# A change to a kernel

A Trainium2 kernel in raw Bass. Each change is traced through the code before it is run; then its result is given, and at the end why.

## The inputs

From the reference program:

~~~python
D_MODEL = 1024
BATCH = 1
SEQ = 512
DEPTH = 2
DEC_BATCH = 8
DEC_SEQ = 4
PAST_LEN = 256
PAGE_SIZE = 128
HEAD_DIM = 64
ROPE_THETA = 10000.0
A_HEADS = 8
A_KV_HEADS = 2
IDX_HEADS = 4
IDX_DIM = 64
A_TOPK_MAX = 256
A_WIDTH = A_HEADS * HEAD_DIM
B_WIDTH = D_MODEL // 2
CONV_W = 3
C_HEADS = 16
C_KV_HEADS = 4
C_WIDTH = C_HEADS * HEAD_DIM
CMP_BLOCK = 32
CMP_STRIDE = 16
SLC_BLOCK = 64
SLC_TOPN = 16
WINDOW = 512
D_FF = ((8 * D_MODEL + 3 * 256 - 1) // (3 * 256)) * 256
LN_EPS = 1e-5
ALPHA = (2 * DEPTH) ** 0.25
BETA = (8 * DEPTH) ** -0.25
Q_BLOCK = 128
N_AB = (DEPTH + 1) // 2
N_C = DEPTH // 2
AB_SIZES = (A_WIDTH, A_KV_HEADS * HEAD_DIM, A_KV_HEADS * HEAD_DIM, IDX_HEADS * IDX_DIM, IDX_DIM, IDX_HEADS,
            B_WIDTH, B_WIDTH, B_WIDTH)
AB_IN = sum(AB_SIZES)
AB_SPLITS = tuple(int(s) for s in np.cumsum(AB_SIZES)[:-1])
C_SIZES = (C_WIDTH,) + (C_KV_HEADS * HEAD_DIM,) * 6 + (3 * C_HEADS,)
C_IN = sum(C_SIZES)
F32 = jnp.float32
~~~

The reference program's inputs, by name, type and shape:

~~~text
x_prompt: float32 [1, 512, 1024]
x_sample: float32 [8, 4, 1024]
cache_a_k: float32 [1, 20, 128, 2, 64]
cache_a_v: float32 [1, 20, 128, 2, 64]
cache_a_ik: float32 [1, 20, 128, 64]
state_b_conv: float32 [1, 8, 2, 512]
cache_c_cmp_k: float32 [1, 20, 128, 4, 64]
cache_c_cmp_v: float32 [1, 20, 128, 4, 64]
cache_c_slc_k: float32 [1, 20, 128, 4, 64]
cache_c_slc_v: float32 [1, 20, 128, 4, 64]
state_c_win_k: float32 [1, 8, 256, 4, 64]
state_c_win_v: float32 [1, 8, 256, 4, 64]
page_table: int32 [8, 2]
ab_w_in: float32 [1, 1024, 2628]
ab_conv_w: float32 [1, 3, 512]
ab_w_out: float32 [1, 1024, 1024]
c_w_in: float32 [1, 1024, 2608]
c_cmp_pe_k: float32 [1, 32, 64]
c_cmp_w1_k: float32 [1, 32, 64, 64]
c_cmp_w2_k: float32 [1, 64, 64]
c_cmp_pe_v: float32 [1, 32, 64]
c_cmp_w1_v: float32 [1, 32, 64, 64]
c_cmp_w2_v: float32 [1, 64, 64]
c_w_out: float32 [1, 1024, 1024]
ffn_w_gate: float32 [2, 1024, 2816]
ffn_w_up: float32 [2, 1024, 2816]
ffn_w_down: float32 [2, 2816, 1024]
ln1_g: float32 [2, 1024]
ln1_b: float32 [2, 1024]
ln2_g: float32 [2, 1024]
ln2_b: float32 [2, 1024]
~~~

## The kernel

This version passes the check below. Parts that the changes do not touch are left out, as marked.

~~~python
from contextlib import ExitStack
import numpy as np
import concourse.bass as bass
from concourse import mybir
ALU = mybir.AluOpType
ACT = mybir.ActivationFunctionType
AX_X = mybir.AxisListType.X
F32 = mybir.dt.float32
F32R = mybir.dt.float32r
BF16 = mybir.dt.bfloat16
I32 = mybir.dt.int32
P = 128
D = 1024
KT = D // P
SEQ = 512
NB = SEQ // P
DEC_B = 8
DEC_T = 4
PAST = 256
PAGE = 128
NPAGE = PAST // PAGE
TS = DEC_B * DEC_T
T = SEQ + TS
HALF = T // 2
HD = 64
# ... lines 26 to 28 left out
TOPK_P = 128
# ... lines 30 to 36 left out
SCALE = HD ** -0.5
BIG = 1e30
TAKEN = -2.0 ** 127
NEW = PAST + TS
A_Q, A_K, A_V, A_IQ, A_IK, A_IW, A_GB, A_GC, A_H = 0, 512, 640, 768, 1024, 1088, 1092, 1604, 2116
# ... lines 42 to 46 left out
    cos, sin = np.cos(ang), np.sin(ang)
    parts = {}
    parts["ident"] = np.eye(P)
    parts["cos"] = np.tile(cos, (4, 1))
# ... lines 51 to 73 left out
    at, n = {}, 0
    for name, a in parts.items():
        at[name] = (n, n + a.shape[1])
        n += a.shape[1]
    return np.concatenate([a.astype(np.float32) for a in parts.values()], 1), at
CONST, AT = constants()
# ... lines 80 to 83 left out
    c.nc, c.dram = nc, dram
    c.n_stage = 0
    sb = lambda n, s, d=F32: ctx.enter_context(nc.sbuf_tensor(n, s, d))
# ... lines 87 to 93 left out
    c.x_sum, c.sq_sum, c.shift = (sb(n, [P, T]) for n in ("x_sum", "sq_sum", "shift"))
    c.eps = sb("eps", [P, 1])
    c.x_hi = sb("x_hi", [P, KT, T], F32R)
    c.x_lo = sb("x_lo", [P, KT, T], F32R)
    c.ln_gb = sb("ln_gb", [P, 4, 2, KT])
    c.w_raw = sb("w_raw", [P, 2, KCH, P])
    c.w_hi = sb("w_hi", [P, 2, KCH, P], F32R)
    c.w_lo = sb("w_lo", [P, 2, KCH, P], F32R)
    c.ps = ctx.enter_context(nc.psum_tensor("ps", [P, 8, 512], F32))
# ... lines 103 to 107 left out
    def sem(signal):
        c.sems.append(c.nc.alloc_semaphore(name=f"{tag}_{signal}"))
        return c.sems[-1]
# ... lines 111 to 115 left out
def halves(ap):
    return ap.rearrange("p (h n) -> p h n", h=2)
def load_unit(c, sp, slot, pieces, raw_in):
    for place, src in pieces:
        sp.dma_start(place(c.w_raw[:, slot]), src).then_inc(raw_in, 16)
class Ahead:
    def __init__(self, c, sem, units, scale=1.0):
        self.c, self.units, self.scale = c, units, scale
        self.raw_in = [sem("ahead_raw0"), sem("ahead_raw1")]
        self.hi_made = sem("ahead_hi")
# ... lines 126 to 132 left out
    def split_hi(self, act, slot):
        self.wait_raw(act, slot)
        split_hi(self.c, act, slot, self.units[slot][1], self.scale).then_inc(self.hi_made, 1)
    def split_lo(self, dve, slot):
        dve.wait_ge(self.hi_made, slot + 1)
        split_lo(self.c, dve, slot, self.units[slot][1], self.scale)
# ... lines 139 to 150 left out
        first = products(0, k)
# ... lines 152 to 156 left out
def pe_unit(c, pe, slot, kt, k0, x_hi, x_lo, bank, start, stop):
    halves_of = [(c.ps[:, bank + h, 0:HALF], slice(h * HALF, (h + 1) * HALF)) for h in range(2)]
    for k in range(kt):
        first, end = start and k == 0, stop and k == kt - 1
        for out, cols in halves_of:
            pe.matmul(out, c.w_hi[:, slot, k, :], x_hi[:, k0 + k, cols], start=first, stop=False)
        for out, cols in halves_of:
            pe.matmul(out, c.w_hi[:, slot, k, :], x_lo[:, k0 + k, cols], start=False, stop=False)
        for out, cols in halves_of:
            last = pe.matmul(out, c.w_lo[:, slot, k, :], x_hi[:, k0 + k, cols], start=False, stop=end)
    return last
def split_hi(c, act, slot, kt, scale=1.0):
    return act.activation(c.w_hi[:, slot, 0:kt, :], c.w_raw[:, slot, 0:kt, :], ACT.Copy, scale=scale)
def split_lo(c, dve, slot, kt, scale=1.0):
    if scale != 1.0:
        return dve.scalar_tensor_tensor(c.w_lo[:, slot, 0:kt, :], c.w_raw[:, slot, 0:kt, :], scale,
                                        c.w_hi[:, slot, 0:kt, :].bitcast(F32), ALU.mult, ALU.subtract)
    return dve.tensor_tensor(c.w_lo[:, slot, 0:kt, :], c.w_raw[:, slot, 0:kt, :],
                             c.w_hi[:, slot, 0:kt, :].bitcast(F32), ALU.subtract)
# ... lines 176 to 185 left out
    def __init__(self, c, sem, tmp):
        self.c = c
        self.x_nat = tmp.enter_context(c.nc.sbuf_tensor("x_nat", [P, NB + 1, D], F32))
        self.ln_nat = tmp.enter_context(c.nc.sbuf_tensor("ln_nat", [64, P], F32))
        self.ident_in, self.const_in, self.ln_in, self.turned, self.evac, self.hi, self.ln_t, self.ln_e = (sem(s) for s in
            ("ident_in", "const_in", "ln_in", "turned", "evac", "x_hi_set", "ln_turned", "ln_evac"))
        self.lo = [sem("x_lo_set_dve"), sem("x_lo_set_pool")]
        self.x_in = [sem(f"x_in{i}") for i in range(KT // 2)]
# ... lines 194 to 205 left out
    def pe(self, pe):
        c = self.c
        pe.wait_ge(self.ident_in, 16)
        for k in range(KT):
            pe.wait_ge(self.x_in[k // 2], 32)
            if k >= 3:
                pe.wait_ge(self.evac, k - 2)
            b0 = 2 + 2 * (k % 3)
            for b in range(NB):
                pe.transpose(c.ps[:, b0, b * P:(b + 1) * P], self.x_nat[:, b, k * P:(k + 1) * P], c.k("ident"))
            pe.transpose(c.ps[:, b0 + 1, 0:TS], self.x_nat[0:TS, NB, k * P:(k + 1) * P],
                         c.k("ident")[0:TS, 0:TS]).then_inc(self.turned, 1)
# ... lines 218 to 242 left out
    def act(self, act, split):
        for k in range(KT):
            act.wait_ge(self.evac, k + 1)
            act.activation(self.c.x_hi[:, k, :], self.c.xT[:, k, :], ACT.Copy).then_inc(self.hi, 1)
            if k in (3, 5):
                split((k - 3) // 2)
    def pool(self, pool):
        c = self.c
        for k in range(1, KT, 2):
            self.low(pool, k)
        pool.memset(c.eps[:, :], EPS)
        pool.wait_ge(self.const_in, 16)
        pool.tensor_copy(c.causal_bf[:, :], c.k("causal"))
        pool.tensor_copy(c.cmp_bf[:, :], c.k("cmp"))
        pool.tensor_copy(c.new_bf[:, :], c.k("new"))
        pool.tensor_scalar(c.ident_big[:, :], c.k("ident"), BIG, None, ALU.mult)
# ... lines 259 to 267 left out
    def __init__(self, c, sem, tmp, name, added):
        self.c, self.added = c, added
        self.sq = tmp.enter_context(c.nc.sbuf_tensor(f"{name}_sq", [P, 2, T], F32))
        self.ready = tmp.enter_context(c.nc.sbuf_tensor(f"{name}_ready", [P, 1], F32))
        self.level, self.shift_set, self.moved, self.squared, self.x_summed, self.sq_summed = (sem(s) for s in
            ("level", "shift_set", "moved", "squared", "x_summed", "sq_summed"))
# ... lines 274 to 338 left out
class Norm:
    early = 2
    def __init__(self, c, sem, tmp, which):
        self.c, self.which = c, which
        sb = lambda n: tmp.enter_context(c.nc.sbuf_tensor(f"norm{which}_{n}", [TOK, CHUNKS], F32))
        self.m2, self.var, self.std, self.rstd = (sb(n) for n in ("m2", "var", "std", "rstd"))
        self.m2_set, self.var_set, self.mean_set, self.centred, self.rooted, self.inverted, self.spread, self.scaled = (
            sem(s) for s in ("m2_set", "var_set", "mean_set", "centred", "rooted", "inverted", "spread", "scaled"))
        self.hi, self.lo = sem("x_hi_set"), [sem("x_lo_set_dve"), sem("x_lo_set_pool")]
        self.done = sem("x_done")
# ... lines 349 to 366 left out
    def dve(self, dve, split=None):
# ... lines 368 to 373 left out
        def scale(k):
# ... lines 375 to 398 left out
    def pool(self, pool):
        c = self.c
        for k in range(1, KT, 2):
            pool.wait_ge(self.done, k // 2 + 1)
            pool.tensor_tensor(c.x_lo[:, k, :], c.xT[:, k, :], c.x_hi[:, k, :].bitcast(F32), ALU.subtract).then_inc(self.lo[1], 1)
    def act(self, act, split=None):
# ... lines 405 to 410 left out
        shift = lambda out, k: act.activation(out, c.xT[:, k, :], ACT.Identity, bias=c.ln_gb[:, self.which, 1, k:k + 1])
        if split:
            for k in range(KT):
                act.wait_ge(self.scaled, k + 1)
                shift(c.x_hi[:, k, :], k).then_inc(self.hi, 1)
                if k % 2 == 1:
                    act.wait_ge(self.hi, k + 1)
                    shift(c.xT[:, k, :], k).then_inc(self.done, 1)
            for k in range(0, KT, 2):
                self.wait_tile(act, k)
                shift(c.xT[:, k, :], k).then_inc(self.done, 1)
        else:
# ... lines 423 to 439 stand in the diff
            n_dma[n % 2] += len(slab) if n >= start.early else 0
            loads.append(16 * n_dma[n % 2])
        with block as blk:
            @blk.sync
            def _(sp):
                start.sync(sp)
                for n, slab in enumerate(slabs):
# ... lines 447 to 449 left out
                        start.sync_late(sp)
                    if n >= 2:
                        sp.wait_ge(hi_made, n - 1)
                        sp.wait_ge(lo_made, n - 1)
                    load_unit(c, sp, n % 2, slab_pieces(w, slab), raw_loaded[n % 2])
# ... lines 455 to 462 stand in the diff
                    if n >= start.early:
# ... lines 464 to 492 stand in the diff
                start.dve_late(dve, 6)
# ... lines 494 to 506 stand in the diff
                pe.wait_ge(lo_made, 2)
                for last in pe_first_pair(c, pe, start):
                    last.then_inc(unit_used, 1)
# ... lines 510 to 519 stand in the diff
    hi_made, lo_made, unit_used, added = sem("hi_made"), sem("lo_made"), sem("unit_used"), sem("added")
    ahead = Ahead(c, sem, following)
    PS = lambda n: 2 * (n % 3)
    with ExitStack() as tmp:
        moments = Moments(c, sem, tmp, name, added)
        with block as blk:
            @blk.sync
            def _(sp):
                for n in range(2, KT + 2):
                    sp.wait_ge(hi_made, n - 1)
                    sp.wait_ge(lo_made, n - 1)
# ... lines 531 to 554 left out
            def _(dve):
                def lo(n):
# ... lines 557 to 587 left out
    block, sem = stage(c, "up")
# ... lines 589 to 592 left out
    silu, prod, h_top, h_rest = sem("silu"), sem("prod"), sem("h_top"), sem("h_rest")
# ... lines 594 to 699 left out
    block, sem = stage(c, "down")
    raw = [sem("raw_a_in"), sem("raw_b_in")]
    hi = [sem("hi_a"), sem("hi_b")]
    lo = [sem("lo_a"), sem("lo_b")]
# ... lines 704 to 782 left out
    block, sem = stage(c, "store")
# ... lines 784 to 821 left out
def stage_rows(c, name, projT, items, fetch=None):
    nc = c.nc
    block, sem = stage(c, name)
    turned, evac_p, evac_s = sem("turned"), sem("evac_p"), sem("evac_s")
    n_ring = min(4, len(items))
    out = [sem(f"out{i}") for i in range(n_ring)]
    with ExitStack() as tmp:
        ring = tmp.enter_context(nc.sbuf_tensor(f"{name}_rows", [P, n_ring, NB + 1, P], F32))
        dst = [ring[:, n % n_ring] if keep is None else keep for n, (_, keep, _) in enumerate(items)]
        sent, before = [0] * n_ring, []
        for n, (_, _, stores) in enumerate(items):
# ... lines 833 to 877 left out
    def __init__(self, scores, biases, n_keys, values, mover):
        self.scores, self.biases, self.n_keys, self.values, self.mover = scores, biases, n_keys, values, mover
        self.chunks = [(c0, min(P, n_keys - c0)) for c0 in range(0, n_keys, P)]
class Group:
    def __init__(self, tiles, n_seg, n_br, gate, leaves):
        self.tiles, self.n_seg, self.n_br, self.gate, self.leaves = tiles, n_seg, n_br, gate, leaves
# ... lines 884 to 888 left out
    block, sem = stage(c, name)
    scored, peaked, scaled, exped, turned, valued = (sem(s) for s in
        ("scored", "peaked", "scaled", "exped", "turned", "valued"))
    moved = {"act": sem("moved_act"), "dve": sem("moved_dve")}
    guarded, inverted, weighed, mixing, mixed, back, top, rest = (sem(s) for s in
        ("guarded", "inverted", "weighed", "mixing", "mixed", "back", "top", "rest"))
# ... lines 895 to 900 left out
    S = lambda j: c.ps[:, j % S_RING, :]
# ... lines 902 to 910 left out
        sb = lambda n, s: tmp.enter_context(nc.sbuf_tensor(f"{name}_{n}", s, F32))
        prob = sb("prob", [P, P_RING, max(t.n_keys for t in tiles)])
        probT = sb("probT", [P, PT_RING, max(len(t.chunks) for t in tiles), P])
        peak, shift, total, total1, inv, weight = (sb(n, [P, n_t]) for n in
            ("peak", "shift", "total", "total1", "inv", "weight"))
        rows = c.x_sum[:, 0:2 * P].rearrange("p (g n) -> p g n", g=2)
# ... lines 917 to 1051 left out
    def __init__(self):
        self.hi, self.lo = [], []
    def queries(self, side, src, dst):
        own, other = rows_of(side), rows_of(1 - side)
# ... lines 1056 to 1058 left out
        own, other = rows_of(side), rows_of(1 - side)
        self.hi += [(hi[own], src), (hi[other], src)]
        self.lo += [(part, src, hi[own], len(self.hi)) for part in (lo[own], lo[other])]
    def fill_hi(self, copy, made, a, b):
        for dst, src in self.hi[a:b]:
            copy(dst, src).then_inc(made, 1)
    def fill_lo(self, eng, made, a, b, done=None):
        for dst, src, hi, n in self.lo[a:b]:
            eng.wait_ge(made, n)
            ins = eng.tensor_tensor(dst, src, hi.bitcast(F32), ALU.subtract)
            if done:
                ins.then_inc(done, 1)
def rows_of(side):
    return slice(side * HD, side * HD + HD)
# ... lines 1073 to 1076 left out
    def __init__(self, n, side, q, keys, bias, values, gate, group, mover, first, last):
        self.n, self.side, self.q, self.keys, self.bias, self.values = n, side, q, keys, bias, values
        self.gate, self.group, self.mover, self.first, self.last = gate, group, mover, first, last
        self.wide = n
        self.short = None
        self.n_chunk = n // P
class Short:
    def __init__(self, heads, bias, gate):
        self.heads, self.bias, self.gate, self.mover = heads, bias, gate, "act"
        self.wide, self.n_chunk = 8 * 32, 2
TURN_P = 4
VALUE_P = 6
def stage_attend_prompt(c, name, tiles, leaf, n_groups, late=None, fetch=None, weave=None):
    nc = c.nc
    block, sem = stage(c, name)
    scored, peaked, exped, inverted, normed, turned, valued = (sem(s) for s in
        ("scored", "peaked", "exped", "inverted", "normed", "turned", "valued"))
    moved = {"act": sem("moved_act"), "dve": sem("moved_dve")}
    top, rest, link, stacked, late_set = sem("top"), sem("rest"), sem("link"), sem("stacked"), sem("late_set")
# ... lines 1096 to 1098 left out
    S = lambda j: c.ps[:, j % 4, :]
# ... lines 1100 to 1106 left out
        return sum(i not in shorts for i in range(j + 1))
    with ExitStack() as tmp:
        sb = lambda n, s: tmp.enter_context(nc.sbuf_tensor(f"{name}_{n}", s, F32))
# ... lines 1110 to 1118 left out
        with block as blk:
# ... lines 1120 to 1248 left out
            def _(act):
                copy = lambda out, in_: act.activation(out, in_, ACT.Copy)
# ... lines 1251 to 1271 left out
class Linked:
    def __init__(self, eng, link):
        self.eng, self.link, self.count = eng, link, 0
    def __call__(self, ins):
        self.count += 1
        ins.then_inc(self.link, 1)
        self.eng.wait_ge(self.link, self.count)
# ... lines 1279 to 1281 left out
        for qb in range(NB):
# ... lines 1283 to 1298 left out
def take_best(dve, linked, scores, bests, n_take):
    n, sem, start = len(scores), linked.link, linked.count
# ... lines 1301 to 1308 left out
    for r in range(-(-n_take // 8)):
        left = n_take - 8 * r
        for x, best in zip(scores, bests):
# ... lines 1312 to 1314 left out
        if left < 8:
            for best in bests:
                after_own()
                step(dve.memset(best[:, left:8], TAKEN))
        for x, best in zip(scores, bests):
            after_own()
            step(dve.match_replace(x, best, x, TAKEN))
# ... lines 1322 to 1433 stand in the diff
                        copy(kikT[:, :, b, g * PAGE:(g + 1) * PAGE], c.ps[:, 4 + n % 3, 0:2 * P].rearrange("p (h n) -> p h n", n=P)).then_inc(page_moved, 1)
                    act.wait_ge(prod, k + 1)
                    copy(c.x_hi[:, 4 + k, 0:SEQ], acc[:, k % 2, 0:SEQ])
                    copy(c.x_hi[:, 4 + k, SEQ:T].rearrange("p (b t) -> p b t", b=DEC_B), sample(acc[:, k % 2])).then_inc(top, 1)
                act.wait_ge(tail_turned, 1)
# ... lines 1439 to 1475 stand in the diff
                    pool.tensor_tensor(by_seq[:, :, 2:], seq(14 + k), seq(18 + k), ALU.mult)
                    pool.tensor_tensor(line[:, 2:SAMPLE], projT[:, 14 + k, 0:SEQ], projT[:, 18 + k, 0:SEQ], ALU.mult).then_inc(u_set, 1)
                    pool.wait_ge(u_set, k + 1)
                    pool.tensor_copy(tail[:, k, 0:16].rearrange("p (b j) -> p b j", j=2), by_seq[:, :, DEC_T:])
                    pool.tensor_copy(tail[:, k, 16:18], line[:, SEQ:SAMPLE]).then_inc(tail_set, 1)
                def low(k):
                    pool.wait_ge(top, k + 1)
                    pool.tensor_tensor(c.x_lo[:, 4 + k, 0:SEQ], acc[:, k % 2, 0:SEQ], c.x_hi[:, 4 + k, 0:SEQ].bitcast(F32), ALU.subtract)
                    pool.tensor_tensor(c.x_lo[:, 4 + k, SEQ:T].rearrange("p (b t) -> p b t", b=DEC_B), sample(acc[:, k % 2]),
                                       c.x_hi[:, 4 + k, SEQ:T].bitcast(F32).rearrange("p (b t) -> p b t", b=DEC_B), ALU.subtract).then_inc(rest, 1)
                gated_input(0)
# ... lines 1487 to 1502 stand in the diff
    block, sem = stage(c, "index_s")
    q_set, scored, relud, mixed, picked, link = (sem(s) for s in ("q_set", "scored", "relud", "mixed", "picked", "link"))
    mix_set = sem("mix_set")
    with ExitStack() as tmp:
        sb = lambda n, s, d=F32: tmp.enter_context(nc.sbuf_tensor(n, s, d))
        iq = sb("is_iq", [P, DEC_B, 32])
        relu = sb("is_relu", [P, 2, NEW])
# ... lines 1510 to 1512 left out
        with block as blk:
            @blk.vector
            def _(dve):
                linked = Linked(dve, link)
# ... lines 1517 to 1519 left out
                for side in range(2):
                    rows = slice(side * HD, side * HD + HD)
# ... lines 1522 to 1530 left out
                for j in range(2):
                    dve.wait_ge(mixed, j + 1)
                    linked(dve.tensor_copy(score[:, j, :], c.ps[:, 2 + j, 0:NEW]))
                    own = score[:, j, PAST:NEW]
# ... lines 1535 to 1557 left out
def sample_groups(n, units, branches, gate, leaves):
    out = []
    for j in range(n):
        tiles = []
        mine = units[4 * j:4 * j + 4]
        for a, (q, cached, n_old, new, bias, value) in enumerate(branches):
            scores = []
# ... lines 1565 to 1579 left out
PAIRS = CMP_W // 2
PHASES = CMP_S // 2
# ... lines 1582 to 1586 left out
def fetch_pair(c, eng, table, step, slot, pages=range(NPAGE)):
# ... lines 1588 to 1590 left out
        page = page_number(eng, table, b * NPAGE + g, cache)
# ... lines 1592 to 1595 left out
    line = c.w_raw[:, :, :, :].rearrange("p s k n -> p (s k n)")
    raw = [line[:, tag * PAIRS * HD:(tag + 1) * PAIRS * HD] for tag in range(2)]
    part = lambda x: [x[:, 0:4, :].rearrange("p k n -> p (k n)")[:, tag * PAIRS * HD:(tag + 1) * PAIRS * HD] for tag in range(2)]
    return raw, part(c.x_hi), part(c.x_lo)
def stage_compress(c, projT, k_cmpT, v_cmp_p, v_cmp_s, stacks, table, slots, n_early, pe_rows, w2d, gates):
    nc = c.nc
    block, sem = stage(c, "compress")
    d, tags = c.dram, ("k", "v")
    w_hi_set, w_lo_set, pe_t, line_hi_set, line_lo_set = (sem(s) for s in
        ("w_hi_set", "w_lo_set", "pe_turned", "line_hi_set", "line_lo_set"))
    hid, shifted, summed, gelu, outp, outm, v_clear = (sem(s) for s in
        ("hid", "shifted", "summed", "gelu", "outp", "outm", "v_clear"))
    turned, stacked = sem("turned"), sem("stacked")
    gate_sig, gate_s, q_blk, kc2 = gates
    sig, picked, link, cleared, kc_stacked = (sem(s) for s in ("sig", "picked", "link", "cleared", "kc_stacked"))
    n_ring = len(slots)
    land = [[sem(f"land_page{g}_{i}") for i in range(n_ring)] for g in range(NPAGE)]
# ... lines 1613 to 1615 left out
    COLS = OLD + 4 * DEC_B * (PAST // CMP_S)
    CUT = COLS // 2 + 1
    steps = [(tag, b) for tag in range(2) for b in range(DEC_B)]
    w_raw, w_hi, w_lo = compress_weights(c)
# ... lines 1620 to 1623 left out
    with ExitStack() as tmp:
# ... lines 1625 to 1646 left out
        with block as blk:
# ... lines 1648 to 1771 left out
            def _(act):
                copy = lambda out, in_: act.activation(out, in_, ACT.Copy)
                def w_high(tag):
                    copy(w_hi[tag].rearrange("p (f h e) -> p f h e", h=2, e=HD), by_phase(w_raw[tag])).then_inc(w_hi_set, 1)
                def shift(tag):
# ... lines 1777 to 1792 left out
                for tag in range(2):
# ... lines 1794 to 1801 left out
                    for b in range(DEC_B):
# ... lines 1803 to 1806 left out
                        copy(tile_of(x_hi, b), turned_of(n)).then_inc(line_hi_set, 1)
# ... lines 1808 to 1812 left out
def program(nc, dram):
    with ExitStack() as ctx:
        c = setup_memory(nc, ctx, dram)
        d = dram
        pair = lambda a, b: [(0, a, HD), (HD, b, HD)]
        a_rope = [pair(A_Q + i * HD, A_Q + (4 + i) * HD) for i in range(4)]
        a_rope += [[(0, A_IQ, P)], [(0, A_IQ + P, P)], [(0, A_K, P)], pair(A_IK, A_IK)]
        a_plain = [[(0, A_V, P)], [(0, A_IW, P)]] + [[(0, A_GB + i * P, P)] for i in range(12)]
        c_rope = [pair(C_Q + p * 512 + h * HD, C_Q + p * 512 + 256 + h * HD) for p in range(2) for h in range(4)]
        c_rope += [[(0, col + i * P, P)] for col in (C_KC, C_KS, C_KW) for i in range(2)]
        c_plain = [[(0, col + i * P, P)] for col in (C_VC, C_VS, C_VW) for i in range(2)]
        c_plain += [[(0, C_G + 48 - P, P)]]
# ... lines 1825 to 1842 stand in the diff
            a_q2, a_k2 = slots[0:8], slots[8:12]
            stacks = Stack()
            for side in range(2):
# ... lines 1846 to 1854 stand in the diff
            best_s = sb("a_best_s", [P, 2, 8])
            stage_index_sample(c, projT, iw[0:TS, NB, :], kikT[:, 1:2], score_s, q_blk)
            def take_sample_keys(dve, sem):
                linked = Linked(dve, sem("sample_link"))
                yield from take_best(dve, linked, [score_s[:, j, :] for j in range(2)], [best_s[:, j, :] for j in range(2)], TOPK_S)
                for j in range(2):
                    dve.tensor_scalar(sel_s[:, j, :], score_s[:, j, :], TAKEN, 1.0, ALU.is_equal, ALU.subtract)
# ... lines 1862 to 1869 left out
            def a_leaves(j):
                def side(s):
                    place = lambda x: x[rows_of(s), 0:4, SEQ + 16 * j:SEQ + 16 * j + 16].rearrange("p h (u t) -> p u h t", t=DEC_T)
# ... lines 1873 to 1888 left out
        with ExitStack() as mem:
# ... lines 1890 to 1899 left out
            p_rows = lambda name, i: d[name][0, 0].rearrange("t g e -> t (g e)")[:, i * P:(i + 1) * P]
            s_rows = lambda name, i: d[name][0].rearrange("b t g e -> (b t) (g e)")[:, i * P:(i + 1) * P]
            w_new = lambda name, i: d[name][0][:, PAST - DEC_T:PAST].rearrange("b t g e -> b t (g e)")[:, :, i * P:(i + 1) * P]
            table = sb("c_table", [1, DEC_B * NPAGE], I32)
# ... lines 1904 to 1907 left out
            def fetch_pages(pool, sem):
                table_in, landed = sem("table_in"), sem("pages_in")
# ... lines 1910 to 1918 left out
                zeroed = sem("w2_zeroed")
# ... lines 1920 to 2052 left out
def page_number(sp, table, at, cache):
    return sp.value_load(table[0:1, at:at + 1], min_val=0, max_val=cache.shape[1] - 1)
# ... lines 2055 to 2124 left out
def kernel(**inputs):
# ... lines 2126 to 2134 left out
    dram["const"] = nc.dram_tensor("in_const", CONST.shape, F32, kind="ExternalInput").ap()
# ... lines 2136 to 2140 left out
~~~

## The check

Each version is built for the chip and then run in the instruction-level simulator with its race detector on. The run must end, and the outputs must be finite and agree with the reference within bounds. A version can fail by a data race, a semaphore race, a deadlock, NaN or inf, wrong values, a read of memory that it has not written, or a refusal by the build. The simulator fills memory that was never written with NaN and refuses most reads of bytes that still belong to an earlier tile.

## Change 1, to the kernel above

~~~diff
--- before.py
+++ after.py
@@ -423,17 +423,112 @@
             for k in range(KT):
                 act.wait_ge(self.scaled, k + 1)
                 shift(c.xT[:, k, :], k).then_inc(self.done, 1)
-def stage_in_proj(c, name, begin, w, n_q, rope_slabs, plain_slabs, projT):
+class Index:
+    FIRST = [4, 5, 9, 7]
+    SCORES, TAKE, STEPS = 5, 11, 9
+    def __init__(self, c, projT, iw, sel, score, best, table, kikT, v_old):
+        self.c, self.projT, self.iw, self.sel, self.score, self.best = c, projT, iw, sel, score, best
+        self.table, self.kikT, self.v_old = table, kikT, v_old
+        self.jobs = [(qb, h) for qb in range(1, NB) for h in range(4)]
+        first = [sum((q + 1) * P for q in range(1, qb)) for qb in range(1, NB + 1)]
+        self.scores = [score[:, first[i]:first[i + 1]] for i in range(NB - 1)]
+        self.relu = [c.sq_sum[:, 0:SEQ], c.shift[:, 0:SEQ]]
+    def begin(self, sem, swapped, summed, unit_used):
+        self.swapped, self.rope_summed, self.unit_used = swapped, summed, unit_used
+        self.iw_turned, self.iw_set, self.scored, self.relud, self.mixed, self.link, self.table_in, self.pages_in = (sem(s) for s in
+            ("iw_turned", "iw_set", "ix_scored", "ix_relud", "ix_mixed", "ix_link", "pg_table_in", "pages_in"))
+    def jobs_at(self, n):
+        return range(2 * (n - self.SCORES), 2 * (n - self.SCORES) + 2) if 0 <= n - self.SCORES < len(self.jobs) // 2 else []
+    def pe(self, pe, n):
+        c = self.c
+        if n == self.SCORES - 1:
+            pe.wait_ge(self.swapped, 3)
+            for b in range(NB):
+                pe.transpose(c.ps[:, 6, b * P:(b + 1) * P], self.projT[:, 9, b * P:(b + 1) * P], c.k("ident"))
+            pe.transpose(c.ps[0:TS, 7, 0:P], self.projT[:, 9, SEQ:T], c.k("ident")).then_inc(self.iw_turned, 1)
+        for j in self.jobs_at(n):
+            qb, h = self.jobs[j]
+            pe.wait_ge(self.rope_summed, 3)
+            if j < 2:
+                pe.wait_ge(self.iw_set, 1)
+            else:
+                pe.wait_ge(self.relud, j - 1)
+            rows, keys = rows_of(h % 2), (qb + 1) * P
+            pe.matmul(c.ps[:, 6 + j % 2, 0:keys], self.projT[rows, 4 + h // 2, qb * P:(qb + 1) * P],
+                      self.projT[rows, 7, 0:keys], start=True, stop=True).then_inc(self.scored, 1)
+    def act(self, act, n):
+        for j in self.jobs_at(n):
+            keys = (self.jobs[j][0] + 1) * P
+            act.wait_ge(self.scored, j + 1)
+            if j >= 2:
+                act.wait_ge(self.mixed, j - 1)
+            act.activation(self.relu[j % 2][:, 0:keys], self.c.ps[:, 6 + j % 2, 0:keys], ACT.Relu, scale=SCALE).then_inc(self.relud, 1)
+    def dve(self, dve, n):
+        c, iw = self.c, self.iw
+        if n == 0:
+            self.linked = Linked(dve, self.link)
+            self.taking = take_best(dve, self.linked, self.scores, [self.best[:, i, :] for i in range(NB - 1)], TOPK_P)
+        if n == self.SCORES - 1:
+            dve.wait_ge(self.iw_turned, 1)
+            dve.tensor_scalar(iw[:, 0:NB, :], c.ps[:, 6, :].rearrange("p (b n) -> p b n", b=NB)[:, :, 0:4], 0.5, None, ALU.mult)
+            dve.tensor_scalar(iw[0:TS, NB, :], c.ps[0:TS, 7, 0:4], 0.5, None, ALU.mult).then_inc(self.iw_set, 1)
+            dve.wait_ge(self.iw_set, 1)
+        for j in self.jobs_at(n):
+            qb, h = self.jobs[j]
+            x, relu = self.scores[qb - 1], self.relu[j % 2][:, 0:(qb + 1) * P]
+            dve.wait_ge(self.relud, j + 1)
+            if h == 0:
+                dve.tensor_scalar(x, relu, iw[:, qb, 0:1], None, ALU.mult).then_inc(self.mixed, 1)
+            else:
+                dve.wait_ge(self.mixed, j)
+                dve.scalar_tensor_tensor(x, relu, iw[:, qb, h:h + 1], x, ALU.mult, ALU.add).then_inc(self.mixed, 1)
+        if n == self.TAKE:
+            dve.wait_ge(self.mixed, len(self.jobs))
+            for qb in range(1, NB):
+                own = self.scores[qb - 1][:, qb * P:(qb + 1) * P]
+                self.linked(dve.scalar_tensor_tensor(own, c.k("causal"), BIG, own, ALU.mult, ALU.add))
+        if n >= self.TAKE:
+            for _ in range(self.STEPS):
+                next(self.taking, None)
+    def dve_end(self, dve):
+        for _ in self.taking:
+            pass
+        for i, x in enumerate(self.scores):
+            dve.tensor_scalar(self.sel[:, i + 1, 0:(i + 2) * P], x, TAKEN, 1.0, ALU.is_equal, ALU.subtract)
+    def pool(self, pool):
+        d, table = self.c.dram, self.table
+        pool.wait_ge(self.unit_used, 2)
+        pool.dma_start(table[:, :], d["page_table"].rearrange("(a b) g -> a (b g)", a=1)).then_inc(self.table_in, 16)
+        pool.wait_ge(self.table_in, 16)
+        for b in range(DEC_B):
+            for g in range(NPAGE):
+                n = b * NPAGE + g
+                page = page_number(pool, table, n, d["cache_a_k"])
+                pool.dma_start(self.kikT[:, 0, b, g * PAGE:(g + 1) * PAGE], d["cache_a_k"][0][bass.ds(page, 1)].rearrange("a p g e -> p (a g e)")).then_inc(self.pages_in, 16)
+                for s in range(2):
+                    pool.dma_start(self.kikT[:, 1, b, g * PAGE + s * HD:g * PAGE + (s + 1) * HD], d["cache_a_ik"][0][bass.ds(page, 1)]
+                                   .rearrange("a p e -> p (a e)")).then_inc(self.pages_in, 16)
+                pool.dma_start(self.v_old[:, b, g, :], d["cache_a_v"][0][bass.ds(page, 1)].rearrange("a p g e -> p (a g e)")).then_inc(self.pages_in, 16)
+        pool.wait_ge(self.pages_in, 16 * 4 * DEC_B * NPAGE)
+def stage_in_proj(c, name, begin, w, n_q, rope_slabs, plain_slabs, projT, index=None):
     nc = c.nc
     block, sem = stage(c, name)
-    slabs = rope_slabs + plain_slabs
-    n_rope = len(rope_slabs)
+    place = list(range(len(rope_slabs) + len(plain_slabs)))
+    if index:
+        place = index.FIRST + [k for k in place if k not in index.FIRST]
+    slabs = [(rope_slabs + plain_slabs)[k] for k in place]
+    is_rope = [k < len(rope_slabs) for k in place]
+    ropes = lambda n: sum(is_rope[0:n])
+    scale_of = lambda n: SCALE if place[n] < n_q else 1.0
+    n_banks = 3 if index else 4
     raw_loaded = [sem("raw0"), sem("raw1")]
     hi_made, lo_made, unit_used = sem("hi_made"), sem("lo_made"), sem("unit_used")
     swapped, cosed, sined, summed = sem("swapped"), sem("cosed"), sem("sined"), sem("summed")
     with ExitStack() as tmp:
         swap = tmp.enter_context(nc.sbuf_tensor(f"{name}_swap", [P, 2, T], F32))
         start = begin(sem, tmp)
+        if index:
+            index.begin(sem, swapped, summed, unit_used)
         n_dma = [0, 0]
         loads = []
         for n, slab in enumerate(slabs):
@@ -455,8 +550,10 @@
             @blk.gpsimd
             def _(pool):
                 start.pool(pool)
+                if index:
+                    index.pool(pool)
             def psum_of(n):
-                return c.ps[:, 2 * (n % 4):2 * (n % 4) + 2, 0:HALF]
+                return c.ps[:, 2 * (n % n_banks):2 * (n % n_banks) + 2, 0:HALF]
             @blk.scalar
             def _(act):
                 def hi(n):
@@ -464,29 +561,32 @@
                         act.wait_ge(raw_loaded[n % 2], loads[n])
                     if n >= 2:
                         act.wait_ge(unit_used, n - 1)
-                    split_hi(c, act, n % 2, KT, SCALE if n < n_q else 1.0).then_inc(hi_made, 1)
+                    split_hi(c, act, n % 2, KT, scale_of(n)).then_inc(hi_made, 1)
                 if start.early:
                     act.sem_inc(hi_made, 1)
                 start.act(act, hi)
                 for n in range(len(slabs)):
                     if 2 <= n + 1 < len(slabs):
                         hi(n + 1)
+                    if index:
+                        index.act(act, n)
                     act.wait_ge(unit_used, n + 1)
-                    if n < n_rope:
-                        if n >= 2:
-                            act.wait_ge(summed, n - 1)
+                    if is_rope[n]:
+                        r = ropes(n)
+                        if r >= 2:
+                            act.wait_ge(summed, r - 1)
                         for qd in range(4):
                             o = 32 * (qd ^ 1)
-                            last = act.activation(halves(swap[32 * qd:32 * qd + 32, n % 2, :]),
+                            last = act.activation(halves(swap[32 * qd:32 * qd + 32, r % 2, :]),
                                                   psum_of(n)[o:o + 32], ACT.Copy)
                         last.then_inc(swapped, 1)
                     else:
-                        act.activation(halves(projT[:, n, :]), psum_of(n), ACT.Copy).then_inc(swapped, 1)
+                        act.activation(halves(projT[:, place[n], :]), psum_of(n), ACT.Copy).then_inc(swapped, 1)
             @blk.vector
             def _(dve):
                 def lo(n):
                     dve.wait_ge(hi_made, n + 1)
-                    split_lo(c, dve, n % 2, KT, SCALE if n < n_q else 1.0).then_inc(lo_made, 1)
+                    split_lo(c, dve, n % 2, KT, scale_of(n)).then_inc(lo_made, 1)
                 if start.early:
                     dve.sem_inc(lo_made, 1)
                 start.dve(dve, lo)
@@ -494,13 +594,18 @@
                 for n in range(len(slabs)):
                     if 2 <= n + 1 < len(slabs):
                         lo(n + 1)
-                    if n < n_rope:
+                    if index:
+                        index.dve(dve, n)
+                    if is_rope[n]:
+                        r, out = ropes(n), projT[:, place[n], :]
                         dve.wait_ge(swapped, n + 1)
-                        dve.tensor_tensor(halves(projT[:, n, :]), psum_of(n), halves(c.k("cos")), ALU.mult).then_inc(cosed, 1)
-                        dve.tensor_tensor(swap[:, n % 2, :], swap[:, n % 2, :], c.k("sin"), ALU.mult).then_inc(sined, 1)
-                        dve.wait_ge(cosed, n + 1)
-                        dve.wait_ge(sined, n + 1)
-                        dve.tensor_tensor(projT[:, n, :], projT[:, n, :], swap[:, n % 2, :], ALU.add).then_inc(summed, 1)
+                        dve.tensor_tensor(halves(out), psum_of(n), halves(c.k("cos")), ALU.mult).then_inc(cosed, 1)
+                        dve.tensor_tensor(swap[:, r % 2, :], swap[:, r % 2, :], c.k("sin"), ALU.mult).then_inc(sined, 1)
+                        dve.wait_ge(cosed, r + 1)
+                        dve.wait_ge(sined, r + 1)
+                        dve.tensor_tensor(out, out, swap[:, r % 2, :], ALU.add).then_inc(summed, 1)
+                if index:
+                    index.dve_end(dve)
             @blk.tensor
             def _(pe):
                 start.pe(pe)
@@ -510,10 +615,12 @@
                 start.pe_late(pe, 6)
                 for n in range(2, len(slabs)):
                     pe.wait_ge(lo_made, n + 1)
-                    if n >= 4:
-                        pe.wait_ge(swapped, n - 3)
-                        pe.wait_ge(cosed, min(n - 3, n_rope))
-                    pe_unit(c, pe, n % 2, KT, 0, c.x_hi, c.x_lo, 2 * (n % 4), True, True).then_inc(unit_used, 1)
+                    if n >= n_banks:
+                        pe.wait_ge(swapped, n - n_banks + 1)
+                        pe.wait_ge(cosed, ropes(n - n_banks + 1))
+                    if index:
+                        index.pe(pe, n)
+                    pe_unit(c, pe, n % 2, KT, 0, c.x_hi, c.x_lo, 2 * (n % n_banks), True, True).then_inc(unit_used, 1)
 def stage_out_proj(c, name, w, row_of, following):
     block, sem = stage(c, name)
     raw_loaded = [sem("raw0"), sem("raw1")]
@@ -1322,112 +1429,67 @@
             yield
     linked.count = start + done
     dve.wait_ge(sem, linked.count)
-def stage_prepare(c, projT, iw, sel, keep_rows, stacks, kikT, v_old):
+def stage_prepare(c, projT, stacks, kikT):
     nc, d = c.nc, c.dram
     block, sem = stage(c, "prepare")
-    scored, relud, summed, link = sem("scored"), sem("relud"), sem("summed"), sem("link")
-    table_in, v_in, page_turned, page_moved = sem("table_in"), sem("v_in"), sem("page_turned"), sem("page_moved")
+    page_turned, page_moved = sem("page_turned"), sem("page_moved")
     conv_in, conv_turned, conv_moved, tail_set, tail_turned, tail_moved, conv_out = (sem(s) for s in
         ("conv_in", "conv_turned", "conv_moved", "tail_set", "tail_turned", "tail_moved", "conv_out"))
     u_set, tapped = sem("u_set"), sem("tapped")
-    conv_link, prod, top, rest, stacked = sem("conv_link"), sem("prod"), sem("top"), sem("rest"), sem("stacked")
+    zeroed, conv_link, prod, top, rest, stacked = (sem(s) for s in ("zeroed", "conv_link", "prod", "top", "rest", "stacked"))
     W = D // 2 // P
-    n_ring = 4
-    n_pool_lo = len(stacks.lo) * 2 // 3
-    land = [sem(f"land{i}") for i in range(n_ring)]
-    jobs = [(qb, h) for qb in range(1, NB) for h in range(4)]
+    n_hi, n_lo = len(stacks.hi), len(stacks.lo)
+    n_pool_lo = n_lo // 3
     pages = [(b, g) for b in range(DEC_B) for g in range(NPAGE)]
     with ExitStack() as tmp:
         sb = lambda n, s, dt=F32: tmp.enter_context(nc.sbuf_tensor(n, s, dt))
-        relu = [c.sq_sum[:, 0:SEQ], c.shift[:, 0:SEQ]]
-        first = [sum((q + 1) * P for q in range(1, qb)) for qb in range(1, NB + 1)]
-        score = sb("ix_score", [P, first[-1]])
-        best = sb("ix_best", [P, NB - 1, 8])
-        table = sb("pg_table", [1, DEC_B * NPAGE], I32)
-        ring = sb("pg_ring", [P, n_ring, 2 * P])
         LINE, SAMPLE = SEQ + DEC_B * (2 + DEC_T), SEQ + 2
         both = sb("cv_both", [76, P])
         bothT = sb("cv_bothT", [P, 76])
         u = sb("cv_u", [P, 2, LINE + 2])
-        acc = sb("cv_acc", [P, 2, LINE + 2])
-        term = sb("cv_term", [P, LINE])
-        terms = [term[:, :], projT[:, 8:10, :].rearrange("p k n -> p (k n)")[:, 0:LINE]]
+        acc = c.w_raw[:, :, :, :].rearrange("p s k n -> p (s k n)")[:, 0:2 * (LINE + 2)].rearrange("p (i n) -> p i n", i=2)
         tail = sb("cv_tail", [P, W, 18])
         tail_rows = sb("cv_tail_rows", [72, P])
         with block as blk:
             @blk.sync
             def _(sp):
-                sp.dma_start(table[:, :], d["page_table"].rearrange("(a b) g -> a (b g)", a=1)).then_inc(table_in, 16)
                 sp.dma_start(both[0:64, :], d["state_b_conv"][0].rearrange("b j (k p) -> (b j k) p", p=P)).then_inc(conv_in, 16)
                 sp.dma_start(both[64:76, :], d["ab_conv_w"][0].rearrange("j (k p) -> (j k) p", p=P)).then_inc(conv_in, 16)
-                sp.wait_ge(table_in, 16)
-                n_pool = d["cache_a_k"].shape[1]
-                for n, (b, g) in enumerate(pages):
-                    page = sp.value_load(table[0:1, b * NPAGE + g:b * NPAGE + g + 1], min_val=0, max_val=n_pool - 1)
-                    if n >= n_ring:
-                        sp.wait_ge(page_turned, n - n_ring + 1)
-                    sp.dma_start(ring[:, n % n_ring, 0:P], d["cache_a_k"][0][bass.ds(page, 1)]
-                                 .rearrange("a p g e -> p (a g e)")).then_inc(land[n % n_ring], 16)
-                    for s in range(2):
-                        sp.dma_start(ring[:, n % n_ring, P + s * HD:P + (s + 1) * HD], d["cache_a_ik"][0][bass.ds(page, 1)]
-                                     .rearrange("a p e -> p (a e)")).then_inc(land[n % n_ring], 16)
-                    sp.dma_start(v_old[:, b, g, :], d["cache_a_v"][0][bass.ds(page, 1)]
-                                 .rearrange("a p g e -> p (a g e)")).then_inc(v_in, 16)
                 sp.wait_ge(tail_moved, 1)
                 for k in range(W):
                     sp.dma_start(d["b_conv_s"][0].rearrange("b j d -> (b j) d")[:, k * P:(k + 1) * P],
                                  tail_rows[18 * k:18 * k + 16, :]).then_inc(conv_out, 16)
                     sp.dma_start(d["b_conv_p"][0, 0][:, k * P:(k + 1) * P], tail_rows[18 * k + 16:18 * k + 18, :]).then_inc(conv_out, 16)
-                sp.wait_ge(v_in, 16 * len(pages))
                 sp.wait_ge(conv_out, 16 * 2 * W)
             @blk.tensor
             def _(pe):
-                for qb in range(1, NB):
-                    for h in range(4):
-                        j = 4 * (qb - 1) + h
-                        if j >= 4:
-                            pe.wait_ge(relud, j - 3)
-                        rows = rows_of(h % 2)
-                        n = (qb + 1) * P
-                        pe.matmul(c.ps[:, j % 4, 0:n], projT[rows, 4 + h // 2, qb * P:(qb + 1) * P],
-                                  projT[rows, 7, 0:n], start=True, stop=True).then_inc(scored, 1)
                 pe.wait_ge(conv_in, 32)
                 pe.transpose(c.ps[:, 7, 0:76], both[:, :], c.k("ident")[0:76, 0:76]).then_inc(conv_turned, 1)
                 for n in range(len(pages)):
                     if n >= 3:
                         pe.wait_ge(page_moved, n - 2)
-                    pe.wait_ge(land[n % n_ring], 48 * (n // n_ring + 1))
                     for h in range(2):
-                        last = pe.transpose(c.ps[:, 4 + n % 3, h * P:(h + 1) * P], ring[:, n % n_ring, h * P:(h + 1) * P], c.k("ident"))
+                        last = pe.transpose(c.ps[:, 4 + n % 3, h * P:(h + 1) * P], kikT[:, h, pages[n][0], pages[n][1] * PAGE:(pages[n][1] + 1) * PAGE], c.k("ident"))
                     last.then_inc(page_turned, 1)
                 pe.wait_ge(tail_set, W)
                 pe.transpose(c.ps[0:72, 7, P:2 * P], tail[:, :, :].rearrange("p k n -> p (k n)"), c.k("ident")).then_inc(tail_turned, 1)
             def sample(line):
                 return line[:, SAMPLE:].rearrange("p (b t) -> p b t", b=DEC_B)[:, :, 0:DEC_T]
+            def seq(slab):
+                return projT[:, slab, SEQ:T].rearrange("p (b t) -> p b t", b=DEC_B)
             @blk.scalar
             def _(act):
                 copy = lambda out, in_: act.activation(out, in_, ACT.Copy)
-                for qb in range(1, NB):
-                    for h in range(4):
-                        j = 4 * (qb - 1) + h
-                        n = (qb + 1) * P
-                        act.wait_ge(scored, j + 1)
-                        if j >= 2:
-                            act.wait_ge(summed, j - 1)
-                        act.activation(relu[j % 2][:, 0:n], c.ps[:, j % 4, 0:n], ACT.Relu, scale=SCALE).then_inc(relud, 1)
+                stacks.fill_hi(copy, stacked, 0, n_hi // 2)
                 act.wait_ge(conv_turned, 1)
                 copy(bothT[:, :], c.ps[:, 7, 0:76]).then_inc(conv_moved, 1)
                 act.wait_ge(conv_moved, 1)
-                stacks.fill_hi(copy, stacked, 0, len(stacks.hi))
+                stacks.fill_hi(copy, stacked, n_hi // 2, n_hi)
                 for k in range(W):
                     act.wait_ge(u_set, k + 1)
-                    if k >= 1:
-                        act.wait_ge(prod, k)
                     if k >= 2:
                         act.wait_ge(rest, k - 1)
-                    for j, out in enumerate([acc[:, k % 2, 0:LINE]] + terms):
-                        last = act.activation(out, u[:, k % 2, j:j + LINE], ACT.Copy, scale=bothT[:, 64 + j * W + k:65 + j * W + k])
-                    last.then_inc(tapped, 1)
+                    act.activation(acc[:, k % 2, 0:LINE], u[:, k % 2, 0:LINE], ACT.Copy, scale=bothT[:, 64 + k:65 + k]).then_inc(tapped, 1)
                     for n in range(k * len(pages) // W, (k + 1) * len(pages) // W):
                         b, g = pages[n]
                         act.wait_ge(page_turned, n + 1)
@@ -1439,37 +1501,26 @@
                 copy(tail_rows[:, :], c.ps[0:72, 7, P:2 * P]).then_inc(tail_moved, 1)
             @blk.vector
             def _(dve):
-                linked = Linked(dve, link)
-                linked(dve.tensor_scalar(iw[:, 0:NB, :], keep_rows[:, 0:NB, :], 0.5, None, ALU.mult))
-                linked(dve.tensor_scalar(iw[0:TS, NB, :], keep_rows[0:TS, NB, :], 0.5, None, ALU.mult))
-                scores = [score[:, first[i]:first[i + 1]] for i in range(NB - 1)]
-                for j, (qb, h) in enumerate(jobs):
-                    n = (qb + 1) * P
-                    x = scores[qb - 1]
-                    dve.wait_ge(relud, j + 1)
-                    if h == 0:
-                        dve.tensor_scalar(x, relu[j % 2][:, 0:n], iw[:, qb, 0:1], None, ALU.mult).then_inc(summed, 1)
-                    else:
-                        dve.wait_ge(summed, j)
-                        dve.scalar_tensor_tensor(x, relu[j % 2][:, 0:n], iw[:, qb, h:h + 1], x, ALU.mult, ALU.add).then_inc(summed, 1)
-                dve.wait_ge(summed, len(jobs))
-                for qb in range(1, NB):
-                    own = scores[qb - 1][:, qb * P:(qb + 1) * P]
-                    linked(dve.scalar_tensor_tensor(own, c.k("causal"), BIG, own, ALU.mult, ALU.add))
-                for _ in take_best(dve, linked, scores, [best[:, i, :] for i in range(NB - 1)], TOPK_P):
-                    pass
-                for i, x in enumerate(scores):
-                    dve.tensor_scalar(sel[:, i + 1, 0:(i + 2) * P], x, TAKEN, 1.0, ALU.is_equal, ALU.subtract)
-                stacks.fill_lo(dve, stacked, n_pool_lo, len(stacks.lo))
+                linked = Linked(dve, conv_link)
+                dve.wait_ge(conv_moved, 1)
+                for k in range(W):
+                    line = acc[:, k % 2, :]
+                    dve.wait_ge(tapped, k + 1)
+                    for j in (1, 2):
+                        linked(dve.scalar_tensor_tensor(line[:, 0:LINE], u[:, k % 2, j:j + LINE], bothT[:, 64 + j * W + k:65 + j * W + k],
+                                                        line[:, 0:LINE], ALU.mult, ALU.add))
+                    dve.tensor_tensor(line[:, 0:SEQ], line[:, 0:SEQ], projT[:, 10 + k, 0:SEQ], ALU.mult)
+                    dve.tensor_tensor(sample(line), sample(line), seq(10 + k), ALU.mult).then_inc(prod, 1)
+                    part = n_lo - n_pool_lo
+                    stacks.fill_lo(dve, stacked, n_pool_lo + k * part // W, n_pool_lo + (k + 1) * part // W)
             @blk.gpsimd
             def _(pool):
-                linked = Linked(pool, conv_link)
-                linked(pool.memset(u[:, :, 0:2], 0.0))
-                seq = lambda slab: projT[:, slab, SEQ:T].rearrange("p (b t) -> p b t", b=DEC_B)
+                pool.memset(u[:, :, 0:2], 0.0).then_inc(zeroed, 1)
+                pool.wait_ge(zeroed, 1)
                 pool.wait_ge(conv_moved, 1)
                 def gated_input(k):
                     if k >= 2:
-                        pool.wait_ge(tapped, k - 1)
+                        pool.wait_ge(prod, k - 1)
                     line = u[:, k % 2]
                     by_seq = line[:, SAMPLE:].rearrange("p (b t) -> p b t", b=DEC_B)
                     pool.tensor_copy(by_seq[:, :, 0:2], bothT[:, 0:64].rearrange("p (b j k) -> p k b j", b=DEC_B, j=2)[:, k])
@@ -1487,16 +1538,9 @@
                 for k in range(W):
                     if k + 1 < W:
                         gated_input(k + 1)
-                    line = acc[:, k % 2, :]
-                    pool.wait_ge(tapped, k + 1)
-                    for part in terms:
-                        linked(pool.tensor_tensor(line[:, 0:LINE], line[:, 0:LINE], part, ALU.add))
-                    pool.tensor_tensor(line[:, 0:SEQ], line[:, 0:SEQ], projT[:, 10 + k, 0:SEQ], ALU.mult)
-                    pool.tensor_tensor(sample(line), sample(line), seq(10 + k), ALU.mult).then_inc(prod, 1)
                     if k >= 1:
                         low(k - 1)
                 low(W - 1)
-                pool.wait_ge(rest, W)
                 stacks.fill_lo(pool, stacked, 0, n_pool_lo)
 def stage_index_sample(c, projT, iw_rows, ikT, score, q_blk):
     nc = c.nc
@@ -1825,18 +1869,23 @@
         with ExitStack() as mem:
             sb = lambda n, s, dt=F32: mem.enter_context(nc.sbuf_tensor(n, s, dt))
             projT = sb("a_projT", [P, 22, T])
-            stage_in_proj(c, "a_in", lambda sem, tmp: Load(c, sem, tmp), d["ab_w_in"][0], 4, a_rope, a_plain, projT)
+            iw = sb("a_iw", [P, NB + 1, 4])
+            sel = sb("a_sel", [P, NB, SEQ], BF16)
+            v_old = sb("a_v_old", [P, DEC_B, NPAGE, P])
+            kikT = sb("a_kikT", [P, 2, DEC_B, PAST])
+            with ExitStack() as tmp:
+                score = tmp.enter_context(nc.sbuf_tensor("ix_score", [P, P * (2 + 3 + 4)], F32))
+                best = tmp.enter_context(nc.sbuf_tensor("ix_best", [P, NB - 1, 8], F32))
+                table = tmp.enter_context(nc.sbuf_tensor("pg_table", [1, DEC_B * NPAGE], I32))
+                stage_in_proj(c, "a_in", lambda sem, tmp: Load(c, sem, tmp), d["ab_w_in"][0], 4, a_rope, a_plain, projT,
+                              Index(c, projT, iw, sel, score, best, table, kikT, v_old))
             v_rows = sb("a_v_rows", [P, NB + 1, P])
-            iw_full = sb("a_iw_rows", [P, NB + 1, P])
-            iw = sb("a_iw", [P, NB + 1, 4])
             p_rows = lambda name: d[name][0, 0].rearrange("t g e -> t (g e)")
             s_rows = lambda name: d[name][0].rearrange("b t g e -> (b t) (g e)")
             stage_rows(c, "a_rows", projT, [
                 (6, None, [(0, p_rows("a_k_p"), s_rows("a_k_s"))]),
                 (7, None, [(0, d["a_ik_p"][0, 0], d["a_ik_s"][0].rearrange("b t e -> (b t) e"))]),
-                (8, v_rows, [(0, p_rows("a_v_p"), s_rows("a_v_s"))]),
-                (9, iw_full, [])])
-            sel = sb("a_sel", [P, NB, SEQ], BF16)
+                (8, v_rows, [(0, p_rows("a_v_p"), s_rows("a_v_s"))])])
             reuse_semaphores(c)
             a_more = sb("a_more_stacks", [P, 2, SEQ], F32R)
             slots = idle_slots(c) + [a_more[:, e, :] for e in range(2)]
@@ -1846,9 +1895,7 @@
                 for i in range(4):
                     stacks.queries(side, projT[rows_of(side), i, 0:SEQ], a_q2[2 * i + side])
                 stacks.keys(side, projT[rows_of(side), 6, 0:SEQ], a_k2[2 * side], a_k2[2 * side + 1])
-            kikT = sb("a_kikT", [P, 2, DEC_B, PAST])
-            v_old = sb("a_v_old", [P, DEC_B, NPAGE, P])
-            stage_prepare(c, projT, iw, sel, iw_full[:, :, 0:4], stacks, kikT, v_old)
+            stage_prepare(c, projT, stacks, kikT)
             sel_s = sb("a_sel_s", [P, 2, NEW], BF16)
             q_blk = sb("a_q_blk", [P, DEC_B, 2, 4, DEC_T])
             score_s = sb("a_score_s", [P, 2, NEW])
~~~

### Trace

1. Hunks in diff order.
- New class `Index`: PE transposes into banks 6/7, score matmuls into bank `6 + j % 2`, ACT relu into `sq_sum`/`shift`, DVE mixing and `take_best`, Pool DMAs into `table`, `kikT`, `v_old`; eight new semaphores. `stage_in_proj` reorders slabs by `place`; `n_banks` = 3.
- Pool block calls `index.pool`; `psum_of` uses `n % n_banks`.
- ACT loop: `scale_of`, rope index `r`, output `place[n]`, `index.act`.
- DVE loop: the same indices, `index.dve`, `dve_end`.
- PE loop: waits rewritten with `n_banks`, `index.pe`.
- `stage_prepare`: index work and page ring removed; PE transposes `kikT` itself; `acc` now aliases `w_raw`; ACT does one tap.
- DVE takes taps 1, 2 and the gating; Pool waits on `prod`, `zeroed`.
- Pool loses the adds and `pool.wait_ge(rest, W)`.
- `program`: `iw`, `sel`, `v_old`, `kikT`, `score`, `best`, `table` allocated before `a_in`; `iw_full` removed.

2. Order of slabs. 8 rope and 14 plain slabs. `place` = [4,5,9,7,0,1,2,3,6,8,10..21]. `is_rope` is true at n = 0,1,3,4,5,6,7,8. `ropes(n)`: 0,1,2,2,3,4,5,6,7,8, then 8. `scale_of` gives SCALE at n = 4..7 (places 0..3), 1.0 at n = 0,1. Banks: n=0→0,1; n=1→2,3; n=2→4,5; n=3→0,1. `pe_first_pair` is left out; banks 0..3 for n = 0,1 are the same under both moduli.

3. Is a projection bank overwritten while read? At n=3 PE waits `swapped >= 1`, `cosed >= ropes(1) = 1`: both readers of slab 0. At n=5 (banks 4,5, slab 2 plain): `swapped >= 3`. At n=6: `swapped >= 4`, `cosed >= ropes(4) = 3`, the third rope being n=3. At n=21: `swapped >= 19`, `cosed >= 8`. ACT and DVE on one bank are separated by `dve.wait_ge(swapped, n + 1)`. The `swap` slot: r=2 (n=3) waits `summed >= 1`, r=7 waits `summed >= 6`. All closed.

4. Banks 6/7. At n=4 PE waits `swapped >= 3`, the ACT copy of slab n=2 into `projT[:, 9]`, then transposes. DVE reads after `iw_turned`. Do earlier users remain? `Load.pe` uses `b0 = 6` at k = 2, 5, evacuated under `evac`; `pe_late(pe, 6)`/`dve_late(dve, 6)` are left out. `dve_late` precedes the DVE loop, and PE at n=3 waits `cosed >= 1` from that loop; whether its reads are linked to that increment lies in omitted lines. Jobs run at n = 5..10, j = 0..11. j=0,1 wait `iw_set >= 1`, which hangs only on the bank-7 read; the bank-6 read is the earlier instruction on the same DVE queue, which the Trainium skill's page "PSUM — Partial Sum Buffer" calls strict FIFO. j≥2 waits `relud >= j-1`, the relu of job j-2 in the same bank. `summed >= 3` covers slabs 4, 5, 7. `keys` ≤ 512 fits one bank.

5. Can the woven waits form a cycle? ACT at n=5: `hi(6)` needs unit 4; `index.act` needs `scored` 1, 2; PE issues them before unit 5, after `lo_made >= 6` (DVE at n=4), `swapped >= 3`, `iw_set` (DVE n=4). At n=6: relu j=2 needs `mixed >= 1`, made in DVE n=5 after `lo(6)` and `relud` 1; j=3 needs `mixed >= 2`, same trip. PE job 2 needs `relud >= 1` from ACT n=5. Each wait points to the same or an earlier trip, ahead of the blocking point: no cycle. DVE accumulation is linked by `mixed >= j`; at h=0 a fresh `x` is written. At n=11 `mixed >= 12`, then linked causal adds; `take_best` reads `linked.count` at its first `next`, after those three links. Its body is partly left out.

6. Pool DMAs. `table_in` gates the loads; 16 pages × 4 DMAs × 16 = 1024, waited only at the full count `16 * 4 * DEC_B * NPAGE`. Destinations are disjoint: K page 128 columns, IK twice 64 columns. No intermediate wait exists, so different increments cannot meet it. `kikT` and `v_old` are fresh tensors. `value_load` moves from SP to Pool; the Trainium skill does not say anything on it.

7. In-place transposition of `kikT`. PE reads page n, both h, increments `page_turned`; ACT waits `page_turned >= n+1` and writes the same page columns. Other pages are disjoint. PE reuses bank `4 + n % 3` after `page_moved >= n-2`. Bank 7 tail: `tail_set >= W` follows Pool's `conv_moved` wait. Closed.

8. `acc` size: LINE = 512 + 48 = 560, 2 × 562 = 1124 floats; `w_raw` holds at least 2 × 8 × 128 = 2048. No printed line of this stage loads `w_raw`. ACT writes `acc[k%2]` after `rest >= k-1`, which follows `top` and `prod`. DVE reads after `tapped >= k+1`, which follows `u_set`. Taps are linked; `u` index `j + LINE` ≤ 562. Is `u[559..561]` written? `by_seq` spans 514..561, 48 = 8 × 6, all filled. `sample(line)` touches acc up to 514+42+3 = 559 < 560. Pool rewrites `u` slot after `prod >= k-1`, covering DVE's tap reads; its own `tail` reads are ordered as earlier, through its wait `u_set >= k` in `gated_input(k-1)`, whose increment comes from a Pool instruction issued after those reads.

9. Cycle in `prepare`? ACT finishes all `fill_hi` before its loop, so `stacked` is complete. k=2: ACT needs `u_set` 3 (Pool, after `prod` 1) and `rest` 1 (`low(0)`, after `top` 1). k=3: `u_set` 4 needs `prod` 2, `rest` 2 follows; `top` 2 comes from ACT k=1. No cycle.

10. The removed `pool.wait_ge(rest, W)`: what did it guard? `low(k)` writes `x_lo[:, 4+k]` and reads `acc`, `x_hi[:, 4+k]`. Pool's `fill_lo` then writes stack slots from `idle_slots(c)`, left out. In the passing code ACT's `fill_hi` writes query slots with no order against `low`'s writes other than before the loop, and DVE's `fill_lo` ran with no wait on `rest`. The slots must survive together with the convolution output in columns 4..7 into the next stages, so they cannot be the same bytes `low` writes. With `n_pool_lo` cut from two thirds to one third, DVE now takes the middle entries during the k loop; these read `projT[:, 0:4]`, `projT[:, 6]` and hi slots under `stacked`. One question stays: query entries (omitted lines 1056–1058) may have `dst` overlapping a slot written by `fill_hi`; `eng.wait_ge(made, n)` orders that. The old wait plausibly served `terms`/`acc`; no printed conflict remains.

11. Space. During `a_in`, added per partition: `sel` 4096, `v_old` 8192, `kikT` 16384, `score` 4608, `iw` 80, `best` 96, `table` 64 = 33520 B, beside `projT` 47872, `x_nat` 20480, `swap` 4352. `KCH`, the constants and lines 87–93 are left out, so the total cannot be formed. The old `prepare` held the same tensors plus `ring` 4096, conv buffers about 12 KiB, `a_more` 4096, `v_rows`/`iw_full` 5120: about 25.5 KiB against 25.3 KiB of `x_nat`, `swap`, `ln_nat`. The peak is about level. Semaphores: eight more in `a_in`, count not formable.

12. Weighing. No printed line shows a certain fault. The riskiest new access is the score matmul j=0 into bank 6 after DVE's read of `iw`, closed by `pe.wait_ge(self.iw_set, 1)`; next are space in `a_in`, the Pool page loads and the dropped `rest` wait. The forecast is a pass.

Verdict before the run: it passes the check (chance of passing: 62 in 100).

### Result

The version failed with a data race.

~~~text
RaceCondition: Serialization hazard (Pool instruction with Q7 core 4 writing SBUF partitions 64-79 then Pool instruction with Q7 core 0 writing SBUF partitions 64-79): the earlier instruction is Pool instruction #108 and engine Pool is only synchronized with Pool instructions through #104 when the current instruction issues; two Q7 cores both reading, or both writing, the same 16 SBUF partitions at the same time can corrupt data and hang the Pool engine (seen on trn2 hardware). Make the Pool engine wait for the earlier instruction's completion before it issues the current one.
Earlier instruction:
I-2589 :  PL TensorTensor out=[dt.float32r@x_lo_set+4320:[[4352, 128], [1, 32]]] in=[dt.float32@w_raw_set+1076:[[2816, 128], [6, 8], [1, 4]], dt.float32@x_hi_set+4320:[[4352, 128], [1, 32]]] op=AluOpType.subtract  update:S[prepare3_rest]++1
Current instruction:
I-2591 :  PL TensorTensor wait:S[prepare3_stacked]>=1 out=[dt.float32r@w_hi_set+180224:[[2816, 64], [1, 512]]] in=[dt.float32@a_projT_set:[[11968, 64], [1, 512]], dt.float32@w_hi_set:[[2816, 64], [1, 512]]] op=AluOpType.subtract 
~~~

## Trying a fix

The earlier instruction is the second subtract of `low(3)`: `x_lo` offset 4320 is 7 * 544 + 512. It starts at partition 0, so Q7 core 4 writes partitions 64-79. The current one is a 64-partition subtract of `stacks.fill_lo`; its output offset 180224 is 64 * 2816, so it starts at partition 64 and core 0 writes partitions 64-79. Its wait, `stacked >= 1`, orders it after ACT, not after Pool #108; Pool is synchronized only through #104. The bytes differ, but the partitions are shared between cores. Deleting `pool.wait_ge(rest, W)` set this off. Pool must wait for the last `low` before the first half-height subtract; `rest` already counts that. Inside `fill_lo` the printed operands start at partition 0 or 64 and are 64 partitions high, so no 16 partitions are served by two different cores, and one wait suffices.

~~~diff
--- before.py
+++ after.py
@@ -1542,4 +1542,5 @@
                         low(k - 1)
                 low(W - 1)
+                pool.wait_ge(rest, W)
                 stacks.fill_lo(pool, stacked, 0, n_pool_lo)
 def stage_index_sample(c, projT, iw_rows, ikT, score, q_blk):
~~~

The wait asks for `rest` at 4, and the four `low` calls ahead of it on Pool supply exactly that, so the reported pair is separated and no cycle arises. The other printed Pool compute in the stage starts at partition 0, ahead of the wait. No memory or semaphore is added. The residual risk is a later fault that this stop hid, such as in the DVE taps, the `w_raw` alias or the output values; a pass is likely. Chance of passing: 86 in 100.

The patched version passed the check.

The run confirms that the one restored line clears the reported hazard and that no later fault stops this stage; the patched version was not run on a chip. It cures the fault: Pool's first half-height subtract now issues after the last `low` completes. It gives up only the overlap between those two on Pool. The rest of the change stays, and no other printed place needs mending. That one wait is enough for the whole of `fill_lo` also rests on the left-out body of `queries`; there the passing run settles it, not the printed lines.

## Why change 1 failed

The deciding rule comes from the message: two Q7 cores must not both write, or both read, the same 16 partitions at once, even in different tensors. The Trainium skill's "GPSIMD Engine Reference" says that consecutive Pool instructions are no barrier between cores. Before the change, `pool.wait_ge(rest, W)` drained `low` ahead of `fill_lo`. The message reports possible corruption and hangs on trn2; a chip was not run.

The trace in hindsight. Step 10 reached the deleted wait and dismissed it: "The old wait plausibly served `terms`/`acc`; no printed conflict remains." That conclusion is false. It tested byte overlap only and assumed that two Pool instructions on different tensors need no order.

The code pointed elsewhere. Only Pool increments `rest`, so the wait made Pool drain its own work directly before `fill_lo`. `Stack` pairs `lo[other]` with `src` and `hi[own]`, `queries` also computes `own, other`, and the call passes `projT[rows_of(side), i, 0:SEQ]`. That signals outputs shifted by 64 partitions from their inputs, right after a 128-partition write. The body of `queries` is left out, but these lines called for keeping the question open. Step 12 named the dropped wait last among the risks.

In step 11, `x_nat`, `swap` and `ln_nat` total 25344 B, which is 24.75 KiB, not 25.3 KiB; this does not bear on the result.

To carry over. For Pool compute instructions with no wait for the earlier one's completion between them, whether a wait was removed or never there, count the Q7 cores from each operand's start partition. Two different cores must not both write, or both read, the same 16 partitions, even where the bytes differ.
